# A change to a kernel

A Trainium2 kernel in raw Bass. Each change is traced through the code before it is run; then its result is given, and at the end why.

## The inputs

From the reference program:

~~~python
D_MODEL = 1024
BATCH = 1
SEQ = 512
DEPTH = 2
HEAD_DIM = 64
A_GROUPS = ((128, 1), (512, 4), (2048, 16))
A_HEADS_PER_GROUP = 4
A_N_GROUPS = len(A_GROUPS)
A_WIDTH = A_N_GROUPS * A_HEADS_PER_GROUP * HEAD_DIM
A_OUT = A_HEADS_PER_GROUP * HEAD_DIM
BLK = 128
B_CHUNK = 128
B_GROUPS = 4
B_WIDTH = 512
B_GROUP_DIM = B_WIDTH // B_GROUPS
C_WINDOWS = (2, 4, 8, 16)
C_GROUPS = len(C_WINDOWS)
C_WIDTH = 512
C_GROUP_DIM = C_WIDTH // C_GROUPS
N_BRANCH = 3
D_FF = 2816
EPS = 1e-6
Q_OFF = 0
K_OFF = Q_OFF + A_WIDTH
V_OFF = K_OFF + A_WIDTH
UB_OFF = V_OFF + A_WIDTH
VB_OFF = UB_OFF + B_WIDTH
C_OFF = VB_OFF + B_WIDTH
G_OFF = C_OFF + C_WIDTH
IN_WIDTH = G_OFF + N_BRANCH * D_MODEL
kernel_name = "hybrid_dilated_gmlp_pool_macaron"
_drawn_inputs = setup_inputs
def setup_inputs(seed: int = 0) -> dict:
    key = jax.random.key(seed)
    ks = jax.random.split(key, 32)
    f32 = jnp.float32
    nrm = lambda k, shape, fan_in: jax.random.normal(k, shape, f32) * (fan_in ** -0.5)
    gain = lambda k, shape: 1.0 + 0.05 * jax.random.normal(k, shape, f32)
    small = lambda k, shape: 0.01 * jax.random.normal(k, shape, f32)
    L = DEPTH
    return {
        "x": jax.random.normal(ks[0], (BATCH, SEQ, D_MODEL), f32),
        "ffn1_norm": gain(ks[1], (L, D_MODEL)),
        "ffn1_w_gate": nrm(ks[2], (L, D_MODEL, D_FF), D_MODEL),
        "ffn1_w_up": nrm(ks[3], (L, D_MODEL, D_FF), D_MODEL),
        "ffn1_w_down": nrm(ks[4], (L, D_FF, D_MODEL), D_FF),
        "mix_norm": gain(ks[5], (L, D_MODEL)),
        "w_in": nrm(ks[6], (L, D_MODEL, IN_WIDTH), D_MODEL),
        "b_gate": small(ks[7], (L, N_BRANCH * D_MODEL)),
        "b_ln_g": gain(ks[8], (L, B_WIDTH)),
        "b_ln_b": small(ks[9], (L, B_WIDTH)),
        "b_w_s": nrm(ks[10], (L, B_GROUPS, B_CHUNK, B_CHUNK), B_CHUNK),
        "b_b_s": gain(ks[11], (L, B_GROUPS, B_CHUNK)),
        "c_w": nrm(ks[12], (L, C_GROUPS, C_GROUP_DIM, C_GROUP_DIM), C_GROUP_DIM),
        "c_scale": gain(ks[13], (L, C_GROUPS, C_GROUP_DIM)),
        "w_proj_a": nrm(ks[14], (L, A_OUT, D_MODEL), A_OUT),
        "w_proj_b": nrm(ks[15], (L, B_WIDTH, D_MODEL), B_WIDTH),
        "w_proj_c": nrm(ks[16], (L, C_WIDTH, D_MODEL), C_WIDTH),
        "w_out": nrm(ks[17], (L, D_MODEL, D_MODEL), D_MODEL),
        "ffn2_norm": gain(ks[18], (L, D_MODEL)),
        "ffn2_w_gate": nrm(ks[19], (L, D_MODEL, D_FF), D_MODEL),
        "ffn2_w_up": nrm(ks[20], (L, D_MODEL, D_FF), D_MODEL),
        "ffn2_w_down": nrm(ks[21], (L, D_FF, D_MODEL), D_FF),
        "final_norm": gain(ks[22], (D_MODEL,)),
    }
def setup_inputs(seed=0):
    import zlib
    import numpy as np
    out = dict(_drawn_inputs(seed))
    spreads = {}
    factors = {'b_gate': 8.0,
     'b_ln_g': 4.196,
     'b_ln_b': 31.628,
     'b_b_s': 2.793,
     'c_scale': 2.969,
     'ffn2_norm': 3.483}
    for name, (base, spread) in spreads.items():
        noise = np.random.default_rng([zlib.crc32(name.encode()), seed]).standard_normal(out[name].shape)
        drawn = base * np.exp(spread * noise) if base else spread * noise
        out[name] = __import__('jax').numpy.asarray(drawn.astype(out[name].dtype))
    for name, factor in factors.items():
        out[name] = (out[name] * factor).astype(out[name].dtype)
    return out
~~~

## The kernel

This version passes the check below. Parts that the changes do not touch are left out, as marked.

~~~python
from contextlib import ExitStack, contextmanager
import concourse.bass as bass
from concourse import mybir
F32 = mybir.dt.float32
F32R = mybir.dt.float32r
BF16 = mybir.dt.bfloat16
I32 = mybir.dt.int32
ALU = mybir.AluOpType
ACT = mybir.ActivationFunctionType
P = 128
EPS = 1e-6
HEAD_DIM = 64
# ... lines 13 to 15 left out
RES = 4
# ... lines 17 to 20 left out
UNIT_K = 8
UNIT_N = 256
class Count:
    def __init__(self, start=0):
        self.base, self.local, self.outer = start, 0, []
    def next(self, n=1):
        self.local += n
        return self.base + self.local
    def now(self, more=0):
        return self.base + (self.local + more)
# ... lines 31 to 46 left out
def trunk(nc, x, ffn1_norm, ffn1_w_gate, ffn1_w_up, ffn1_w_down, mix_norm, w_in, b_gate, b_ln_g,
# ... lines 48 to 50 left out
    S = x.shape[1]
    KD = D // P
# ... lines 53 to 56 left out
    A_OUT = HEADS * HEAD_DIM
    A_WIDTH = GROUPS * A_OUT
# ... lines 59 to 65 left out
    NEAR = 3 * P
# ... lines 67 to 70 left out
    PART_AT = (0, 10, 22)
    DOWN_K = [(2 * p0, 2 * p1) for p0, p1 in PART_PAIRS]
    HALF = x.shape[1] // 2
    KH = KD // 2
    Q = KH * P
    T1_, T3_, T2_, T4_, B11_, B21_, B22_ = (i * Q for i in range(7))
    A11_, A12_, A22_, S1_, S2_, S3_, S4_ = range(7)
# ... lines 78 to 80 left out
    with ExitStack() as ctx:
# ... lines 82 to 84 left out
        KB_ = 1024
# ... lines 86 to 92 left out
        acc = at("acc", 98 * KB_, S)
        wide = at("wide", 100 * KB_, 5 * S)
        gs, us = wide[:, S:3 * S], wide[:, 3 * S:5 * S]
# ... lines 96 to 99 left out
        acc_hi = at("acc_hi", 178 * KB_, S, F32R)
# ... lines 101 to 103 left out
        M = 118 * KB_
        act_hi = at("act_hi", M, UNIT_K * S, F32R)
        act_lo = at("act_lo", M + 16 * KB_, UNIT_K * S, F32R)
        s_hi = at("s_hi", M + 32 * KB_, 7 * KH * HALF, F32R)
        s_lo = at("s_lo", M + 60 * KB_, 7 * KH * HALF, F32R)
        s_sum = at("s_sum", M + 60 * KB_, 7 * KH * HALF)
        raw7 = at("raw7", 16 * KB_, UNIT_K * UNIT_N)
        hi_d = at("hi_d", 32 * KB_, UNIT_K * UNIT_N, F32R)
        raw7_lo = at("raw7_lo", 16 * KB_, UNIT_K * UNIT_N, F32R)
        raw_lo = [at(f"raw_lo{s}", (48 + 8 * s) * KB_, UNIT_K * UNIT_N, F32R) for s in range(2)]
        hi7_0 = at("hi7_0", 32 * KB_, 7 * Q, F32R)
        T7_AT = [(24, 64 + 16 * a, 72 + 16 * a) for a in range(2)]
# ... lines 116 to 123 stand in the diff
        x_out = at("x_out", M, TILES * D)
        vb = at("vb", M, TILES * BW)
        w_s = at("w_s", M + 8 * KB_, KB * CHUNK)
        bias_s = at("bias_s", M + 10 * KB_, KB * CHUNK)
# ... lines 128 to 136 left out
        vT = [at("vT0", M + 20 * KB_, 2 * S), at("vT1", M + 36 * KB_, 2 * S), us]
# ... lines 138 to 169 left out
        psum = [ctx.enter_context(nc.psum_tensor(f"psum{s}", [P, 2 * S], F32)) for s in range(2)]
        side = [ctx.enter_context(nc.psum_tensor(f"side{s}", [P, 2 * S], F32)) for s in range(2)]
        def sem(name):
            return ctx.enter_context(nc.semaphore(name))
# ... lines 174 to 191 left out
        unit_done = sem("unit_done")
        half_done = sem("half_done")
        scored_b = sem("scored_b")
        evacuated = [sem(f"evacuated{s}") for s in range(2)]
        side_done = [sem(f"side_done{s}") for s in range(2)]
        side_evacuated = [sem(f"side_evacuated{s}") for s in range(2)]
# ... lines 198 to 207 left out
        silu_made = sem("silu_made")
        act_made = sem("act_made")
        act_hi_made = sem("act_hi_made")
        act_ready = sem("act_ready")
# ... lines 212 to 231 left out
        merged_hi_made = sem("merged_hi_made")
        merged_ready = sem("merged_ready")
        dve_step = sem("dve_step")
        turned = sem("turned")
# ... lines 236 to 242 stand in the diff
        s_hi_made = sem("s_hi_made")
        s_ready = sem("s_ready")
        block = ctx.enter_context(nc.Block())
        PHASE = 6 * 2 * 3 * KD
# ... lines 247 to 255 left out
        def buffers7(n, s0):
            i = index7(n)
            return ((raw7, raw[1 - s0], raw[s0])[i % 3], (raw7_lo, raw_lo[1 - s0], raw_lo[s0])[i % 3],
                    t7_sum[s0][i % 3], t7_lo[s0][i % 3], (hi7_0, hi7_1[s0])[i % 2])
        def home_d(d, w):
            return w, w_hi[w] if d else hi_d, w_lo[w]
        def blocks(t):
            return t[:, :].rearrange("p (h k c n) -> p h k c n", h=2, k=KH, c=2)
# ... lines 264 to 268 left out
        def _(sp):
# ... lines 270 to 277 left out
            for vec in (ffn1_norm, final_norm, mix_norm, ffn2_norm, b_gate, c_scale):
# ... lines 279 to 284 left out
                sp.dma_start(vectors[row:row + src.shape[0], :], src).then_inc(gains_loaded if vec is ffn1_norm else vectors_loaded, 16)
# ... lines 286 to 288 left out
            def load(parts):
# ... lines 290 to 292 left out
                dst = raw[slot][:, 0:UNIT_K * n].rearrange("p (k n) -> p k n", n=n)
                for c, src in reversed(list(enumerate(parts))):
                    w = src.shape[2]
                    sp.dma_start(dst[:, 0:src.shape[1], c * w:(c + 1) * w], src).then_inc(raw_loaded[slot], 16)
# ... lines 297 to 301 left out
            def load7(src, i):
                dst = load7.dst[i % 3]
                sp.dma_start(dst[:, 0:src.shape[1] * UNIT_N].rearrange("p (k n) -> p k n", n=UNIT_N), src).then_inc(loaded7[i % 3], 16)
            def load_ffn(layer, w_gate, w_up, w_down, opened):
                s0 = 1 - load.slot if opened else load.slot
# ... lines 307 to 310 left out
                def done(n):
                    sp.wait_ge(unit_done, g0 + n + 3)
# ... lines 313 to 317 left out
                for b, (p0, p1) in enumerate(PART_PAIRS):
# ... lines 319 to 331 left out
                    for d in range(D_PAIRS):
# ... lines 333 to 341 left out
                        else:
                            r = home_d(d, load.slot)[0]
                            dst = raw[r][:, 0:(k1 - k0) * UNIT_N].rearrange("p (k n) -> p k n", n=UNIT_N)
                            sp.dma_start(dst, src).then_inc(raw_loaded[r], 16)
# ... lines 346 to 382 left out
        def _(pool):
# ... lines 384 to 422 left out
            for layer in range(DEPTH):
                pool.wait_ge(side_evacuated[1], 4 + layer * 4 + (2 * layer + 1) * (PART_PAIRS[2][1] - PART_PAIRS[1][0]))
# ... lines 425 to 427 left out
        def _(pe):
# ... lines 429 to 432 left out
            def begin(s):
                pe.wait_ge(evacuated[s], counts[f"ev{s}"].next())
                return psum[s]
            def begin_side(s):
                pe.wait_ge(side_evacuated[s], counts[f"sv{s}"].next())
                return side[s]
            def unit():
                pe.wait_ge(split_made, counts["unit"].next())
                slot = pe_slot[0]
                pe_slot[0] = 1 - slot
                return w_hi[slot], w_lo[slot]
# ... lines 444 to 472 left out
            def norm_sums(by_token):
                first = counts["acc"].now() == 0
                pe.wait_ge(acc_ready, counts["acc"].next(1 + KD))
                o = begin_side(0)
                if first:
                    mm = nc.tensor.matmul(o[:, 0:S], ones[:, :], acc[:, :], start=True, stop=True)
                else:
                    pe.wait_ge(acc_split, counts["acc_split"].next())
                    nc.tensor.matmul(o[:, 0:S], ones_r[:, :], acc_hi[:, :], start=True, stop=False)
# ... lines 482 to 485 left out
            def token_sums(o, at_col):
                for t in range(TILES):
                    mm = nc.tensor.matmul(o[:, at_col + t:at_col + t + 1], acc[:, t * P:(t + 1) * P], ones[:, 0:1],
                                          start=True, stop=True)
                return mm
# ... lines 491 to 502 stand in the diff
                o, o2 = begin(s), begin_side(s)
                _, w_lo_, _, t, hi = buffers7(n, s0)
                m = counts["unit7"].now()
                counts["unit7"].next()
                def w(at_col):
                    return lambda k: hi[:, at_col + k * P:at_col + (k + 1) * P]
                def t_lo(at_col):
                    return lambda k: t[:, at_col + k * P:at_col + (k + 1) * P]
# ... lines 511 to 526 stand in the diff
                columns(o, unit(), h_hi, h_lo, range(KD), True, True,
                        pause=lambda: norm_sums(False)).then_inc(unit_done, 1)
                for n in range(2, 2 * PART_PAIRS[0][1]):
                    columns(begin(n % 2), unit(), h_hi, h_lo, range(KD), True, True).then_inc(unit_done, 1)
                for b, (p0, p1) in enumerate(PART_PAIRS):
                    if b == 1:
                        pe.wait_ge(s_ready, counts["s"].next())
                    if b > 0:
                        for n in range(PART_AT[b], PART_AT[b] + 2 * (p1 - p0)):
                            unit7(n, s0)
                    def need_act(k):
                        if k % 2 == 0:
                            pe.wait_ge(act_ready, counts["act"].next())
                    for d in range(D_PAIRS):
                        o = begin(d % 2)
                        whi, wlo = unit()
                        if d == 0 and b > 0:
                            whi, wlo = home_d(d, s0)[1:]
                        ks = range(2 * (p1 - p0))
                        columns(o, (whi, wlo), act_hi, act_lo, ks, True, True, need=need_act if d == 0 else None,
                                halves=b == len(PART_PAIRS) - 1).then_inc(unit_done, 1)
# ... lines 548 to 561 left out
            nc.tensor.transpose(psum[0][:, 0:GAINS], vectors[0:GAINS, :], ident[0:GAINS, 0:GAINS]).then_inc(vectors_turned, 1)
# ... lines 563 to 583 left out
            mm.then_inc(unit_done, 1)
            pe.wait_ge(vectors_loaded, 16 * 5)
            nc.tensor.transpose(begin_side(1)[:, 0:N_VEC], vectors[0:N_VEC, :], ident[0:N_VEC, 0:N_VEC]).then_inc(vectors_turned, 1)
            for layer in range(DEPTH):
                ffn()
                o = begin(0)
                columns(o, unit(), h_hi, h_lo, range(KD), True, True, need=need_h).then_inc(unit_done, 1)
                norm_sums(True)
                pe.wait_ge(head_made, counts["head"].now(1))
# ... lines 593 to 598 left out
                columns(o, unit(), h_hi, h_lo, range(KD), True, True).then_inc(unit_done, 1)
# ... lines 600 to 607 left out
                for u in range(2):
                    o = begin(u)
                    columns(o, unit(), h_hi, h_lo, range(KD), True, True).then_inc(unit_done, 1)
                    pool_out(u)
                def rows(s, n):
# ... lines 613 to 621 left out
                    mm.then_inc(unit_done, 1)
# ... lines 623 to 631 left out
                def turn_values(u):
                    pe.wait_ge(evacuated[u % 2], counts[f"ev{u % 2}"].now(1))
# ... lines 634 to 641 left out
                for u in range(GROUPS):
                    columns(begin(u % 2), unit(), h_hi, h_lo, range(KD), True, True).then_inc(unit_done, 1)
# ... lines 644 to 649 left out
                for s in (1, 0):
                    columns(begin(s), unit(), h_hi, h_lo, range(KD), True, True).then_inc(unit_done, 1)
# ... lines 652 to 676 left out
                def score_pair(n):
# ... lines 678 to 688 left out
                    for g in range(1, GROUPS):
                        q, k = g * S + r * P, (GROUPS + g) * S + r * P
                        col = NEAR + (g - 1) * P
# ... lines 692 to 710 left out
                def value_pair(n):
# ... lines 712 to 717 left out
                    for m, (g, t, c0, q0, q1) in enumerate(parts):
                        for b in range(2):
                            col = t * A_WIDTH + g * A_OUT + (2 * jp + b) * HEAD_DIM
# ... lines 721 to 733 left out
                def project(last_head=False):
# ... lines 735 to 738 left out
                    columns(begin(1), unit(), yc_hi, yc_lo, range(KB), True, True).then_inc(unit_done, 1)
                pe.wait_ge(y_ready, counts["y"].next(2))
                project(True)
                with rounds(pe, D_PAIRS - 1, counts, unit=6, ev0=3, ev1=3):
                    for s in (0, 1, 0):
                        columns(begin(s), unit(), h_hi, h_lo, range(KD), True, True).then_inc(unit_done, 1)
                    project()
                counts["merged"].next(D_PAIRS)
                def need_merged(k):
                    if k % 2 == 0:
                        pe.wait_ge(merged_ready, counts["merged"].now(k // 2 + 1 - D_PAIRS))
                for s in OUT_BANKS:
                    o = begin(s) if s < 2 else begin_side(0)
                    columns(o, unit(), m_hi, m_lo, range(KD), True, True, need=need_merged).then_inc(unit_done, 1)
# ... lines 753 to 765 left out
            pe.wait_ge(acc_ready, counts["acc"].next(1 + KD))
            token_sums(psum[1], SUMS_AT).then_inc(sums_made, 1)
# ... lines 768 to 773 left out
        def _(act):
# ... lines 775 to 778 left out
            def split(k=UNIT_K, n=UNIT_N, parts=1):
# ... lines 780 to 782 left out
                act.wait_ge(unit_done, counts["unit"].now(2))
                nc.scalar.activation(w_hi[s][:, 0:k * n], raw[s][:, 0:k * n], ACT.Copy).then_inc(hi_made, 1)
            def taken(s):
                if s < 2:
                    act.wait_ge(evacuated[s], counts[f"ev{s}"].next())
                else:
                    act.wait_ge(side_evacuated[s - 2], counts[f"se{s - 2}"].next())
# ... lines 790 to 798 left out
            def residual(gain, d, s):
# ... lines 800 to 802 left out
                if d == D_PAIRS - 1:
                    norms[0] += 1
                    act.wait_ge(acc_ready, norms[0] * (1 + KD))
                    nc.scalar.activation(acc_hi[:, :], acc[:, :], ACT.Copy).then_inc(acc_hi_made, 1)
            def last_residual(d, s):
                if d == D_PAIRS - 1:
                    act.wait_ge(x_half, 1)
                    nc.scalar.activation(us[:, 0:S], xT[:, 2 * d * S:(2 * d + 1) * S], ACT.Square).then_inc(sq_made, 1)
                    taken(s)
                    nc.scalar.activation(us[:, S:2 * S], xT[:, (2 * d + 1) * S:(2 * d + 2) * S], ACT.Square).then_inc(sq_made, 1)
# ... lines 813 to 815 left out
            def root(cols=None):
                counts["sd0"].next()
                act.wait_ge(side_evacuated[0], counts["se0"].next())
# ... lines 819 to 825 left out
            def ffn(layer, gain, last):
                g0 = counts["unit"].now()
                s0 = 1 - slot[0] if last else slot[0]
                def sums_hi(made, which):
                    act.wait_ge(s_made, counts["s"].now(made))
                    for q in which:
                        a = slice(q * KH * HALF, (q + 1) * KH * HALF)
                        nc.scalar.activation(s_hi[:, a], s_sum[:, a], ACT.Copy).then_inc(s_hi_made, 1)
                def silu():
                    nc.scalar.activation(gs[:, :], gs[:, :], ACT.Silu).then_inc(silu_made, 1)
                def inner(i):
# ... lines 837 to 844 left out
                    act.wait_ge(evacuated[0], counts["ev0"].next())
# ... lines 846 to 849 left out
                def inner_hi(i):
                    act.wait_ge(act_made, counts["act"].next())
                    nc.scalar.activation(pair(act_hi, i), us[:, :], ACT.Copy).then_inc(act_hi_made, 1)
                def done(n):
                    act.wait_ge(unit_done, g0 + n + 3)
                def hi(dst, src):
                    nc.scalar.activation(dst, src, ACT.Copy).then_inc(hi_made, 1)
                def hi_b1(n):
                    w_raw, w_lo_, t, t_lo, w = buffers7(n, s0)
                    i = index7(n) % 3
                    act.wait_ge(loaded7[i], counts[f"l{i}"].next(16))
                    hi(w[:, B11_:B11_ + 2 * Q].rearrange("p (h k n) -> p h k n", h=2, n=P), blocks(w_raw)[:, :, :, 0, :])
                def hi_t123(n):
                    w_raw, w_lo_, t, t_lo, w = buffers7(n, s0)
                    act.wait_ge(t_made, counts["t"].next())
                    hi(w[:, 0:3 * Q], t[:, 0:3 * Q])
                def hi_rest(n):
                    w_raw, w_lo_, t, t_lo, w = buffers7(n, s0)
# ... lines 868 to 876 stand in the diff
                    r, w, _ = home_d(d, slot[0])
                    slot[0] = 1 - slot[0]
                    if d == 1:
                        act.wait_ge(loaded7[0], counts["l0"].next(16))
                    else:
                        act.wait_ge(raw_loaded[r], counts[f"raw{r}"].next(16))
                    act.wait_ge(unit_done, counts["unit"].now(2))
# ... lines 884 to 888 left out
                for b, (p0, p1) in enumerate(PART_PAIRS):
                    n0, k = PART_AT[b], 2 * (p1 - p0)
                    if b > 0:
                        for n in range(n0, n0 + k):
                            m = counts["unit7"].now()
                            counts["unit7"].next()
# ... lines 895 to 921 stand in the diff
                        end = d == D_PAIRS - 1
                        if not end:
                            split_d(k, d + 1) if b > 0 else split(k)
                            if b == 0 and d < 2:
                                sums_hi(2 + d, HI_ORDER[2:4] if d == 0 else HI_ORDER[4:7])
                        elif not final:
                            hi_b1(n0 + k + D_PAIRS)
                            hi_t123(n0 + k + D_PAIRS)
                            hi_rest(n0 + k + D_PAIRS)
                        elif not last or layer < DEPTH - 1:
                            split()
                        counts["unit"].next()
                        if not final:
                            counts[f"ev{d % 2}"].next()
                        elif last and layer == DEPTH - 1:
# ... lines 937 to 949 left out
            nc.scalar.activation(table[:, 0:GAINS], psum[0][:, 0:GAINS], ACT.Copy).then_inc(table_made, 1)
# ... lines 951 to 957 left out
            def first_weights(q):
                a = slice(q * 2 * UNIT_N, (q + 1) * 2 * UNIT_N)
                act.wait_ge(first_loaded[q], 16)
                nc.scalar.activation(w_hi[0][:, a], raw[0][:, a], ACT.Copy).then_inc(first_hi, 1)
            def keep(d, taken_):
                act.wait_ge(first_h, 2 * d + 2)
                nc.scalar.activation(pair(xT, d), X_IN[d][:, :], ACT.Copy).then_inc(taken_, 1)
# ... lines 965 to 985 left out
            nc.scalar.activation(table[:, GAINS:N_VEC], side[1][:, GAINS:N_VEC], ACT.Copy).then_inc(side_evacuated[1], 1)
            act.wait_ge(side_evacuated[1], counts["se1"].next())
            for layer in range(DEPTH):
# ... lines 989 to 1000 left out
                nc.scalar.activation(w_sT[:, :], side[1][:, 0:KB * P], ACT.Copy).then_inc(side_evacuated[1], 1)
# ... lines 1002 to 1012 left out
                for u in range(2):
                    step()
                    act.wait_ge(evacuated[u], counts[f"ev{u}"].next())
# ... lines 1016 to 1018 left out
                for u in range(2):
                    step()
                    act.wait_ge(unit_done, counts["unit"].now(2))
# ... lines 1022 to 1025 left out
                    mm.then_inc(evacuated[u], 1)
                    counts[f"ev{u}"].next()
                def gating_hi(s):
                    act.wait_ge(yb_made, counts["yb"].next())
                    nc.scalar.activation(pair(yb_hi, s), gs[:, :], ACT.Copy).then_inc(yb_hi_made, 1)
                act.wait_ge(ln_var_made, counts["ln"].next())
                nc.scalar.activation(ln_rs, ln_rs, ACT.Sqrt).then_inc(ln_std_made, 1)
                def take_values(u):
                    s = V_SIDES[u]
                    act.wait_ge(side_done[s], counts[f"sd{s}"].next())
                    nc.scalar.activation(
                        v[:, :].rearrange("p (r n) -> p r n", r=RES)[:, :, u * UNIT_N:(u + 1) * UNIT_N],
                        side[s][:, :].rearrange("p (r n) -> p r n", r=RES), ACT.Copy).then_inc(side_evacuated[s], 1)
                    if s == 0:
                        counts["se0"].next()
                for u in range(GROUPS):
                    step(parts=1 if u < GROUPS - 1 else 2)
                    counts[f"ev{u % 2}"].next()
                take_values(0)
                counts["sd0"].next()
                counts["se0"].next()
                gating_hi(0)
                step(parts=2)
                counts["ev1"].next()
# ... lines 1050 to 1052 left out
                counts["ev0"].next()
                take_values(2)
                step(n=P)
                step(parts=2)
                counts["ev1"].next()
                counts["sd0"].next(PAIRS)
                counts["se0"].next(ATT)
                counts["sd1"].next()
                def head_hi(n):
                    jp, r = divmod(n, RES)
                    act.wait_ge(head_done, counts["head"].next(2))
                    dst = ya_hi[:, jp * S:(jp + 1) * S].rearrange("p (i r) -> p r i", r=RES)[:, r, :]
                    nc.scalar.activation(dst, side[1][:, KEYS:KEYS + P], ACT.Copy).then_inc(ya_hi_made, 1)
                def sigmoids(g, s, col):
                    act.wait_ge(evacuated[s], counts[f"ev{s}"].next())
                    for c in range(2):
                        mm = nc.scalar.activation(gate[g][:, c * S:(c + 1) * S], gate[g][:, c * S:(c + 1) * S], ACT.Sigmoid,
                                                  bias=table[:, bass.ds(col + (g * KD + c), 1)])
# ... lines 1071 to 1075 left out
                def take_turned():
                    act.wait_ge(pT_written, counts["pT_written"].next())
                    nc.scalar.activation(pT[0][:, :], side[1][:, 0:KEYS], ACT.Copy).then_inc(pT_made, 1)
                    act.wait_ge(pT_written, counts["pT_written"].next())
                    nc.scalar.activation(pT[1][:, :], side[0][:, 0:KEYS], ACT.Copy).then_inc(side_evacuated[0], 1)
# ... lines 1081 to 1104 left out
                def project(d, col):
# ... lines 1106 to 1112 left out
                    nc.scalar.activation(pair(m_hi, d), gate[0][:, :], ACT.Copy).then_inc(merged_hi_made, 1)
                project(0, bias_col)
                with rounds(act, D_PAIRS - 1, counts, unit=6, raw0=48, raw1=48, ev0=3, ev1=3, merged=1) as i:
                    col = bias_col + i * 2 + 2
                    for g in range(3):
                        step(KB if g == 2 else UNIT_K)
                        if g < 2:
                            sigmoids(g, g % 2, col)
                    project(i + 1, col)
# ... lines 1122 to 1125 left out
            act.wait_ge(evacuated[1], counts["ev1"].next())
            nc.scalar.activation(norm_cols, norm_cols, ACT.Sqrt).then_inc(std_made, 1)
            act.wait_ge(rstd_made, 1 + 3 * DEPTH)
            for n, (t, c0, c1) in enumerate(OUT_ACT):
                act.wait_ge(turned, D_PAIRS + t + 1)
                nc.scalar.activation(x_out[:, t * D + c0:t * D + c1], (side + psum)[t][:, c0:c1], ACT.Copy,
                                     scale=norm_cols[:, t:t + 1]).then_inc(out_made[1], 1)
                act.wait_ge(out_made[1], n + 1)
                act.dma_start(out[0, t * P:(t + 1) * P, c0:c1], x_out[:, t * D + c0:t * D + c1]).then_inc(stored, 16)
        @block.vector
        def _(dve):
# ... lines 1137 to 1143 stand in the diff
                ins.then_inc(side_evacuated[s], 1)
                return counts[f"se{s}"].next()
            def chain(ins):
                ins.then_inc(dve_step, 1)
                dve.wait_ge(dve_step, counts["step"].next())
# ... lines 1149 to 1155 left out
            def step(k=UNIT_K, n=UNIT_N):
                split(k, n)
                done()
            def done():
                dve.wait_ge(unit_done, counts["unit"].next() + 2)
            def evac(s, ins):
                ins.then_inc(evacuated[s], 1)
                return counts[f"ev{s}"].next()
# ... lines 1164 to 1168 left out
            def residual(scale, gain, d, s):
# ... lines 1170 to 1172 left out
                if d == D_PAIRS - 1:
                    dve.wait_ge(acc_hi_made, counts["acc_hi"].next())
                    nc.vector.tensor_tensor(acc_lo[:, :], acc[:, :], acc_hi[:, :].bitcast(F32), ALU.subtract).then_inc(acc_split, 1)
            def last_residual(scale, d, s):
                if d == D_PAIRS - 1:
                    for c in range(2):
# ... lines 1179 to 1183 left out
                        i_ = nc.vector.scalar_tensor_tensor(x_, src, scale, x_, ALU.mult, ALU.add)
                        if c == 0:
                            i_.then_inc(x_half, 1)
                    dve.wait_ge(evacuated[s], evac(s, i_))
                    for c in range(2):
                        dve.wait_ge(sq_made, counts["sq"].next())
                        dve.wait_ge(acc_ready, counts["acc"].now())
                        nc.vector.tensor_tensor(acc[:, :], acc[:, :], us[:, c * S:(c + 1) * S], ALU.add).then_inc(acc_ready, 1)
# ... lines 1192 to 1199 left out
            def take(scale, d, s):
# ... lines 1201 to 1203 left out
                else:
                    i_ = nc.vector.scalar_tensor_tensor(x_, src, scale, x_, ALU.mult, ALU.add)
                if s < 2:
                    v_ = evac(s, i_)
                    dve.wait_ge(evacuated[s], v_)
                else:
                    v_ = side_out(s - 2, i_)
                    dve.wait_ge(side_evacuated[s - 2], v_)
            def input_lo(gain, d):
                dve.wait_ge(h_hi_made, counts["h_hi"].next())
                for c in range(2):
                    a = bass.ds(d * (2 * S) + c * S, S)
                    i_ = nc.vector.scalar_tensor_tensor(h_lo[:, a], xT[:, a], table[:, bass.ds(gain + 2 * d + c, 1)],
                                                        h_hi[:, a].bitcast(F32), ALU.mult, ALU.subtract)
                i_.then_inc(h_ready, 1)
            def add_squares(sq):
                dve.wait_ge(sq_made, counts["sq"].next())
                for c in range(2):
                    dve.wait_ge(acc_ready, counts["acc"].now())
                    nc.vector.tensor_tensor(acc[:, :], acc[:, :], sq[:, c * S:(c + 1) * S], ALU.add).then_inc(acc_ready, 1)
                    counts["acc"].next()
            def clear_acc():
                nc.vector.memset(acc[:, :], 0.0).then_inc(acc_ready, 1)
# ... lines 1227 to 1237 left out
            def ffn(layer, own, gain, last):
                g0 = counts["unit"].now()
                s0 = 1 - slot[0] if last else slot[0]
                def normalise_input(ks):
                    s_ = s_sum[:, :].rearrange("p (q k t) -> p q k t", q=7, k=KH)
                    for k in ks:
                        dst = s_[:, A11_:S4_ + 1:S4_ - A11_, k, :] if k < KH else s_[:, A12_:A22_ + 1, k - KH, :]
                        i_ = nc.vector.scalar_tensor_tensor(dst, xT[:, k * S:(k + 1) * S].rearrange("p (h t) -> p h t", h=2),
# ... lines 1246 to 1256 left out
                def sums_lo(which):
                    for q in which:
                        dve.wait_ge(s_hi_made, counts["s_hi"].next())
                        a = slice(q * KH * HALF, (q + 1) * KH * HALF)
                        i_ = nc.vector.tensor_tensor(s_lo[:, a], s_sum[:, a], s_hi[:, a].bitcast(F32), ALU.subtract)
                    return i_
                def while_up(i):
                    if i == 1:
                        normalise_input(range(KH))
                    elif i == 2:
                        sums_a()
                        nc.vector.memset(small[:, 126:127], 0.0).then_inc(s_made, 1)
                def behind_pair(i):
                    if i == 1:
                        normalise_input(range(KH, KD)).then_inc(s_made, 1)
                        dve.wait_ge(s_made, layer * 6 + (3 if last else 0) + 1)
                def act_lo_part(i):
# ... lines 1274 to 1279 stand in the diff
                        split()
                    if first:
                        split()
                        inverse_root(False)
                    done()
                    evac(0, scaled(two(gs[:, :]), 0))
                    if not first:
                        split(UNIT_K if i < PART_PAIRS[0][1] - 1 else DOWN_K[0][1])
                    while_up(i)
                    done()
                    v_ = evac(1, scaled(two(us[:, :]), 1))
# ... lines 1291 to 1299 stand in the diff
                    b = blocks(w_raw)
                    chain(nc.vector.tensor_tensor(t[:, 0:2 * Q].rearrange("p (h k n) -> p h k n", h=2, n=P), b[:, :, :, 1, :],
                                                  b[:, 0].rearrange("p k c n -> p c k n"), ALU.subtract))
# ... lines 1303 to 1308 stand in the diff
                    w_raw, w_lo_, t, t_lo, w = buffers7(n, s0)
                    dve.wait_ge(hi_made, counts["hi"].next())
                    nc.vector.tensor_tensor(blocks(w_lo_)[:, :, :, 0, :], blocks(w_raw)[:, :, :, 0, :], w[:, B11_:B11_ + 2 * Q].bitcast(F32)
                                            .rearrange("p (h k n) -> p h k n", h=2, n=P), ALU.subtract).then_inc(part_made, 1)
                    dve.wait_ge(hi_made, counts["hi"].next())
                    nc.vector.tensor_tensor(t_lo[:, 0:3 * Q], t[:, 0:3 * Q], w[:, 0:3 * Q].bitcast(F32),
                                            ALU.subtract).then_inc(part_made, 1)
                def lo_rest(n):
                    w_raw, w_lo_, t, t_lo, w = buffers7(n, s0)
                    dve.wait_ge(hi_made, counts["hi"].next())
                    nc.vector.tensor_tensor(t_lo[:, T4_:T4_ + Q], t[:, T4_:T4_ + Q], w[:, T4_:T4_ + Q].bitcast(F32),
                                            ALU.subtract).then_inc(part_made, 1)
                    dve.wait_ge(hi_made, counts["hi"].next())
                    nc.vector.tensor_tensor(blocks(w_lo_)[:, 1, :, 1, :], blocks(w_raw)[:, 1, :, 1, :], tile7(w, B22_).bitcast(F32), ALU.subtract).then_inc(split_made, 1)
                def split_d(k, d):
                    r, w, lo = home_d(d, slot[0])
                    slot[0] = 1 - slot[0]
                    dve.wait_ge(hi_made, counts["hi"].next())
                    a = slice(0, k * UNIT_N)
                    nc.vector.tensor_tensor(lo[:, a], (raw7 if d == 1 else raw[r])[:, a], w[:, a].bitcast(F32),
# ... lines 1329 to 1366 stand in the diff
                    n0, k = PART_AT[b], 2 * (p1 - p0)
# ... lines 1368 to 1375 stand in the diff
                        clear_acc()
                    for d in range(D_PAIRS):
                        end = d == D_PAIRS - 1
                        if not end:
                            split_d(k, d + 1) if b > 0 else split(k)
                        elif not final:
                            lo_first(n0 + k + D_PAIRS)
                            lo_rest(n0 + k + D_PAIRS)
                        elif not last or layer < DEPTH - 1:
# ... lines 1385 to 1389 left out
                        elif b == 0 and d == 1:
                            sums_lo(HI_ORDER[2:5])
                        elif b == 0 and d == 2:
# ... lines 1393 to 1415 left out
            def first_input(k):
# ... lines 1417 to 1419 left out
                nc.vector.scalar_tensor_tensor(h_lo[:, a], X_IN[d][:, c * S:(c + 1) * S], table[:, T_FFN1 + k:T_FFN1 + k + 1],
                                               h_hi[:, a].bitcast(F32), ALU.mult, ALU.subtract).then_inc(first_h, 1)
# ... lines 1422 to 1450 left out
            nc.vector.tensor_tensor(acc[:, :], total[:, 0:S], total[:, S:2 * S],
                                    ALU.add).then_inc(acc_ready, 1 + KD)
            counts["acc"].next(1 + KD)
            for layer in range(DEPTH):
                ffn(layer, layer * KD + T_FFN1, layer * KD + T_MIX, False)
                def pool_sums(g):
# ... lines 1457 to 1466 left out
                    nc.vector.scalar_tensor_tensor(c[:, PAD + w - 1:CP], cur[:, PAD + w - 1:CP], 1.0 / w,
                                                   c[:, PAD + w - 1:CP], ALU.mult, ALU.subtract).then_inc(pooled, 1)
                    dve.wait_ge(pooled, counts["pooled"].next())
                def yc_lo_part(s):
                    dve.wait_ge(yc_hi_made, counts["yc_hi"].next())
                    for c in range(2):
                        g = 2 * s + c
                        i_ = nc.vector.scalar_tensor_tensor(yc_lo[:, g * S:(g + 1) * S], side[s][:, c * S:(c + 1) * S],
# ... lines 1475 to 1477 left out
                for u in range(2):
# ... lines 1479 to 1487 left out
                    v_ = evac(u, scaled(c2, u))
                    dve.wait_ge(evacuated[u], v_)
# ... lines 1490 to 1529 left out
                def gating(s):
# ... lines 1531 to 1534 left out
                    v_ = side_out(s, nc.vector.tensor_tensor(
# ... lines 1536 to 1545 left out
                def take_values(u):
# ... lines 1547 to 1549 left out
                    for c in range(2):
                        i_ = nc.vector.tensor_tensor(
# ... lines 1552 to 1600 left out
                def score_max(n):
                    dve.wait_ge(side_done[0], counts["side0"].next())
                    nc.vector.memset(small[:, 126:127], 0.0)
                    v_ = side_out(0, masked_max(n, 0, side[0]))
# ... lines 1605 to 1609 left out
                    v_ = evac(1, masked_max(n, 1, psum[1]))
# ... lines 1611 to 1652 left out
                def project(d):
# ... lines 1654 to 1657 left out
                    v_ = evac(0, nc.vector.tensor_tensor(gate[0][:, :], gate[0][:, :], psum[0][:, :], ALU.mult))
# ... lines 1659 to 1663 left out
                    v_ = evac(1, nc.vector.tensor_tensor(gate[2][:, :], gate[2][:, :], psum[1][:, :], ALU.mult))
# ... lines 1665 to 1710 left out
~~~

## The check

Each version is built for the chip and then run in the instruction-level simulator with its race detector on. The run must end, and the outputs must be finite and agree with the reference within bounds. A version can fail by a data race, a semaphore race, a deadlock, NaN or inf, wrong values, a read of memory that it has not written, or a refusal by the build. The simulator fills memory that was never written with NaN and refuses most reads of bytes that still belong to an earlier tile.

## Change 1, to the kernel above

~~~diff
--- before.py
+++ after.py
@@ -116,8 +116,7 @@
         t7_sum = [[at(f"t7_sum{a}{i}", T7_AT[a][i] * KB_, 4 * Q) for i in range(3)] for a in range(2)]
         t7_lo = [[at(f"t7_lo{a}{i}", T7_AT[a][i] * KB_, 4 * Q, F32R) for i in range(3)] for a in range(2)]
         hi7_1 = [at(f"hi7_1{a}", (80 - 16 * a) * KB_, 7 * Q, F32R) for a in range(2)]
-        u2, p1_copy = wide[:, 0:HALF], wide[:, HALF:2 * HALF]
-        u34 = acc
+        p1_copy, u2, p5_copy = wide[:, 0:HALF], wide[:, HALF:2 * HALF], acc[:, 0:HALF]
         x_in = at("x_in", M, TILES * D)
         vectors = at("vectors", M + 16 * KB_, P)
         squares = [at(f"squares{d}", M + (20 + 4 * d) * KB_, 2 * S) for d in range(D_PAIRS)]
@@ -236,7 +235,8 @@
         out_made = [sem(f"out_made_{e}") for e in ("dve", "act")]
         loaded7 = [sem(f"loaded7_{i}") for i in range(3)]
         t_made = sem("t_made")
-        p1_copied = sem("p1_copied")
+        product_copied = sem("product_copied")
+        corner_made = sem("corner_made")
         part_made = sem("part_made")
         product_done = sem("product_done")
         s_made = sem("s_made")
@@ -491,12 +491,12 @@
             def open_ffn():
                 o = begin(0)
                 columns(o, unit(), h_hi, h_lo, range(KD), True, True, need=need_h).then_inc(unit_done, 1)
-            def product(o, col, x, w_h, w_l):
+            def product(o, col, x, w_h, w_l, add=False):
                 for k in range(KH):
                     b = slice((x * KH + k) * HALF, (x * KH + k + 1) * HALF)
                     for n, (l, r) in enumerate(((w_h, s_hi), (w_h, s_lo), (w_l, s_hi))):
-                        mm = nc.tensor.matmul(o[:, col:col + HALF], l(k), r[:, b], start=k == 0 and n == 0,
-                                              stop=k == KH - 1 and n == 2)
+                        mm = nc.tensor.matmul(o[:, col:col + HALF], l(k), r[:, b], start=not add and k == 0 and n == 0,
+                                              stop=k == KH - 1 and n == 2, skip_group_check=True)
                 return mm
             def unit7(n, s0):
                 s = n % 2
@@ -511,16 +511,20 @@
                 def b_lo(h, c):
                     return lambda k: w_lo_[:, ((h * KH + k) * 2 + c) * P:((h * KH + k) * 2 + c + 1) * P]
                 pe.wait_ge(part_made, 3 * m + 1)
-                product(o2, 2 * HALF, A11_, w(B11_), b_lo(0, 0)).then_inc(product_done, 1)
-                product(o, HALF, A12_, w(B21_), b_lo(1, 0)).then_inc(product_done, 1)
+                product(o, 0, A11_, w(B11_), b_lo(0, 0)).then_inc(product_done, 1)
                 pe.wait_ge(part_made, 3 * m + 2)
-                product(o, 0, S2_, w(T2_), t_lo(T2_)).then_inc(product_done, 1)
-                product(o, 2 * HALF, S3_, w(T3_), t_lo(T3_)).then_inc(product_done, 1)
-                product(o, 3 * HALF, S1_, w(T1_), t_lo(T1_)).then_inc(product_done, 1)
+                product(o2, 2 * HALF, S1_, w(T1_), t_lo(T1_)).then_inc(product_done, 1)
+                pe.wait_ge(product_copied, 3 * m + 1)
+                product(o, 0, S2_, w(T2_), t_lo(T2_), add=True).then_inc(product_done, 1)
+                product(o2, 0, A12_, w(B21_), b_lo(1, 0)).then_inc(product_done, 1)
+                pe.wait_ge(product_copied, 3 * m + 2)
+                product(o, 0, S3_, w(T3_), t_lo(T3_), add=True).then_inc(product_done, 1)
+                unit()
+                pe.wait_ge(product_copied, 3 * m + 3)
+                product(o2, 2 * HALF, S4_, w(B22_), b_lo(1, 1), add=True).then_inc(product_done, 1)
                 pe.wait_ge(part_made, 3 * m + 3)
-                product(o2, 0, A22_, w(T4_), t_lo(T4_)).then_inc(product_done, 1)
-                unit()
-                product(o2, HALF, S4_, w(B22_), b_lo(1, 1)).then_inc(unit_done, 1)
+                pe.wait_ge(corner_made, m + 1)
+                product(o, 0, A22_, w(T4_), t_lo(T4_), add=True).then_inc(unit_done, 1)
             def ffn():
                 s0 = 1 - pe_slot[0]
                 o = begin(1)
@@ -868,9 +872,18 @@
                     act.wait_ge(t_made, counts["t"].next())
                     hi(w[:, T4_:T4_ + Q], t[:, T4_:T4_ + Q])
                     hi(tile7(w, B22_), blocks(w_raw)[:, 1, :, 1, :])
+                def copy_product(to, from_, products):
+                    act.wait_ge(product_done, products)
+                    nc.scalar.activation(to, from_, ACT.Copy).then_inc(product_copied, 1)
+                def take_last(n):
+                    done(n)
+                    t, f = (us, ACT.Copy) if n % 2 else (gs, ACT.Silu)
+                    nc.scalar.activation(t[:, HALF:2 * HALF], psum[n % 2][:, 0:HALF], f).then_inc(evacuated[n % 2], 1)
+                    counts[f"ev{n % 2}"].next()
+                def silu_rest():
+                    nc.scalar.activation(gs[:, 0:HALF], gs[:, 0:HALF], ACT.Silu)
+                    nc.scalar.activation(gs[:, 2 * HALF:], gs[:, 2 * HALF:], ACT.Silu).then_inc(silu_made, 1)
                 def up_hi(i):
-                    counts["ev1"].next()
-                    counts["se1"].next()
                     act.wait_ge(act_made, counts["act"].next())
                     nc.scalar.activation(pair(act_hi, i), us[:, :], ACT.Copy).then_inc(act_hi_made, 1)
                 def split_d(k, d):
@@ -895,27 +908,30 @@
                             if n == n0:
                                 done(n - 1)
                                 hi_b1(n + 1)
+                            else:
+                                take_last(n - 1)
+                                act.wait_ge(side_evacuated[1 - n % 2], counts[f"se{1 - n % 2}"].next())
+                                if n % 2:
+                                    silu_rest()
+                            copy_product(p1_copy, psum[n % 2][:, 0:HALF], 6 * m + 1)
+                            if n == n0:
                                 hi_t123(n + 1)
-                            elif n % 2:
-                                counts["ev0"].next()
-                                act.wait_ge(side_evacuated[0], counts["se0"].next())
-                                silu()
-                            else:
+                            elif n % 2 == 0:
                                 up_hi((n - n0) // 2 - 1)
-                            act.wait_ge(product_done, 6 * m + 1)
-                            nc.scalar.activation(p1_copy, side[n % 2][:, S:S + HALF], ACT.Copy).then_inc(p1_copied, 1)
+                            copy_product(u2, psum[n % 2][:, 0:HALF], 6 * m + 3)
+                            copy_product(p5_copy, side[n % 2][:, 2 * HALF:3 * HALF], 6 * m + 2)
                             if n < n0 + k - 1:
-                                if n > n0:
-                                    done(n - 1)
                                 hi_rest(n + 1)
                             else:
                                 split_d(k, 0)
                             if n < n0 + k - 2:
-                                act.wait_ge(product_done, 6 * m + 2)
+                                act.wait_ge(product_done, 6 * m + 4)
                                 hi_b1(n + 2)
                                 act.wait_ge(product_done, 6 * m + 5)
                                 hi_t123(n + 2)
                             counts["unit"].next()
+                        take_last(n0 + k - 1)
+                        counts["se1"].next()
                         up_hi(p1 - p0 - 1)
                     final = b == len(PART_PAIRS) - 1
                     for d in range(D_PAIRS):
@@ -1137,7 +1153,7 @@
             counts = {k: Count() for k in ("unit", "hi", "step", "h_hi", "sq", "acc", "side0", "side1", "std", "rstd",
                                            "silu", "act_hi", "gelu", "ln_std", "yc_hi", "yb_hi", "exp",
                                            "head", "gate", "merged", "pooled", "y", "half", "scored_b", "unit7",
-                                           "l0", "l1", "l2", "s_hi", "t", "acc_hi")}
+                                           "l0", "l1", "l2", "s_hi", "t", "acc_hi", "act", "act_lo")}
             counts |= {k: Count(1) for k in ("ev0", "ev1", "se0", "se1")}
             slot = [0]
             def side_out(s, ins):
@@ -1274,6 +1290,7 @@
                     dve.wait_ge(act_hi_made, counts["act_hi"].next())
                     nc.vector.tensor_tensor(pair(act_lo, i), us[:, :], pair(act_hi, i).bitcast(F32),
                                             ALU.subtract).then_inc(act_ready, 1)
+                    counts["act_lo"].next()
                 def inner(i):
                     first = i == 0
                     if not (first and not last):
@@ -1291,9 +1308,13 @@
                     dve.wait_ge(evacuated[1], v_)
                     dve.wait_ge(silu_made, counts["silu"].next())
                     nc.vector.tensor_tensor(us[:, :], us[:, :], gs[:, :], ALU.mult).then_inc(act_made, 1)
+                    counts["act"].next()
                     act_lo_part(i)
                     behind_pair(i)
                 def t_sums(n):
+                    t_sums_first(n)
+                    t_sum_last(n)
+                def t_sums_first(n):
                     w_raw, w_lo_, t, t_lo, w = buffers7(n, s0)
                     i = index7(n) % 3
                     dve.wait_ge(loaded7[i], counts[f"l{i}"].next(16))
@@ -1303,6 +1324,9 @@
                     i_ = nc.vector.tensor_tensor(tile7(t, T2_), tile7(t, T3_), b[:, 0, :, 0, :], ALU.add)
                     i_.then_inc(t_made, 1)
                     dve.wait_ge(t_made, counts["t"].next())
+                def t_sum_last(n):
+                    w_raw, w_lo_, t, t_lo, w = buffers7(n, s0)
+                    b = blocks(w_raw)
                     nc.vector.tensor_tensor(tile7(t, T4_), b[:, 1, :, 0, :], tile7(t, T2_), ALU.subtract).then_inc(t_made, 1)
                     dve.wait_ge(t_made, counts["t"].next())
                 def lo_first(n):
@@ -1329,38 +1353,45 @@
                                             ALU.subtract).then_inc(split_made, 1)
                     if d == 1:
                         counts["l0"].next(16)
-                def two_halves(t):
-                    return t.rearrange("p (h t) -> p h t", h=2)
-                def twice(t):
-                    return t.unsqueeze(1).broadcast_to([P, 2, HALF])
-                def unit7(b, n, n0, k, pending):
+                def two_blocks(t):
+                    return t.rearrange("p (q t) -> p q t", t=HALF)[:, 0:3:2, :]
+                def times_gate():
+                    dve.wait_ge(evacuated[1], counts["ev1"].now())
+                    dve.wait_ge(side_evacuated[1], counts["se1"].now())
+                    dve.wait_ge(silu_made, counts["silu"].next())
+                    nc.vector.tensor_tensor(us[:, :], us[:, :], gs[:, :], ALU.mult).then_inc(act_made, 1)
+                    counts["act"].next()
+                def unit7(n, n0, k, pending):
                     s = n % 2
                     m = counts["unit7"].now()
                     counts["unit7"].next()
                     dst = us if s else gs
+                    if pending is not None:
+                        times_gate()
                     if n < n0 + k - 1:
                         lo_first(n + 1)
                     else:
                         split_d(k, 0)
-                    dve.wait_ge(product_done, 6 * m + 3)
-                    dve.wait_ge(p1_copied, m + 1)
-                    chain(nc.vector.tensor_tensor(wide[:, :].rearrange("p (q t) -> p q t", t=HALF)[:, 0:3 + 4 * s:2 + 4 * s, :],
-                                                  two_halves(psum[s][:, 0:S]), twice(p1_copy), ALU.add))
+                    if n > n0:
+                        done()
+                    if n < n0 + k - 2:
+                        t_sums_first(n + 2)
+                    dve.wait_ge(product_done, 6 * m + 5)
+                    dve.wait_ge(product_copied, 3 * m + 3)
+                    dve.wait_ge(act_made, counts["act"].now())
+                    dve.wait_ge(act_ready, counts["act_lo"].now())
+                    nc.vector.tensor_tensor(dst[:, 3 * HALF:], psum[s][:, 0:HALF], p5_copy, ALU.add).then_inc(corner_made, 1)
+                    counts[f"ev{s}"].next()
+                    if n < n0 + k - 2:
+                        t_sum_last(n + 2)
                     if n < n0 + k - 1:
                         lo_rest(n + 1)
-                    dve.wait_ge(product_done, 6 * m + 5)
-                    chain(nc.vector.tensor_tensor(two_halves(u34[:, :]), two_halves(psum[s][:, S:2 * S]), twice(u2), ALU.add))
-                    evac(s, nc.vector.tensor_tensor(dst[:, 3 * HALF:], psum[s][:, 3 * HALF:], u34[:, 0:HALF], ALU.add))
+                    dve.wait_ge(product_done, 6 * m + 6)
+                    side_out(s, nc.vector.tensor_tensor(two_blocks(dst), two_blocks(side[s][:, :]), two_halves(wide[:, 0:S]), ALU.add))
                     if pending is not None:
                         act_lo_part(pending)
-                    if n < n0 + k - 2:
-                        t_sums(n + 2)
-                    done()
-                    v_ = side_out(s, nc.vector.tensor_tensor(dst[:, HALF:3 * HALF], side[s][:, 0:S], u34[:, :], ALU.add))
-                    if s == 1:
-                        dve.wait_ge(side_evacuated[1], v_)
-                        dve.wait_ge(silu_made, counts["silu"].next())
-                        nc.vector.tensor_tensor(us[:, :], us[:, :], gs[:, :], ALU.mult).then_inc(act_made, 1)
+                def two_halves(t):
+                    return t.rearrange("p (h t) -> p h t", h=2)
                 for i in range(PART_PAIRS[0][1]):
                     inner(i)
                 for b, (p0, p1) in enumerate(PART_PAIRS):
@@ -1368,8 +1399,10 @@
                     if b > 0:
                         pending = None
                         for n in range(n0, n0 + k):
-                            unit7(b, n, n0, k, pending)
+                            unit7(n, n0, k, pending)
                             pending = (n - n0) // 2 if n % 2 else None
+                        done()
+                        times_gate()
                         act_lo_part(p1 - p0 - 1)
                     final = b == len(PART_PAIRS) - 1
                     if final:
~~~

### Trace

1. Hunks in order.
 - Buffers: `p1_copy` = wide[0:HALF], `u2` = wide[HALF:2·HALF], `p5_copy` = acc[0:HALF]. `u34` goes.
 - Semaphores: `product_copied` (3 per unit) and `corner_made` (1 per unit) replace `p1_copied`.
 - PE: `product` gets `add`. The seven products are reordered into psum[s] bank 0 and both banks of side[s].
 - ACT: `copy_product`, `take_last` and `silu_rest` are new; `up_hi` loses two counts.
 - DVE: counters "act" and "act_lo" are new; `t_sums` is split; `unit7` is rewritten; `done` and `times_gate` follow the last unit.

2. Algebra. T4 is B21−T2, so its product is added. psum[s] col 0 holds P1=A11·B11, then +S2·T2=U2, then +S3·T3=U3, then +A22·T4=C21. side col 0 is A12·B21. side col 512 is S1·T1=P5, then +S4·B22. The corner is U3+P5, as before. `two_blocks` gives side block 0 + P1 = C11 and side block 2 + U2 = P5+S4·B22+U2 = C12. Destination blocks 0, 1, 2, 3 receive C11, C21, C12, C22. The removed code put U3+T4-product at HALF and U4+B22-product at 2·HALF. The values match.

3. Do the start flags clear a live sum? The Trainium skill's PSUM page says a starting matmul clears the bits of its whole 2 KiB bank. HALF is 256, so side col 512 is byte 2048, bank 1, and the A12·B21 start at col 0 clears only bank 0. P5's bits in bank 1 survive for the later `add=True`. psum[s] has one start per unit. Closed.

4. Are the product counts right? The increments are P1=1, S1=2, S2=3, A12=4, S3=5, S4=6; the last product takes `unit_done`. ACT waits 6m+1 for P1, 6m+3 for U2 and 6m+2 for P5, and copies in that order. PE waits 3m+1 before S2, 3m+2 before S3 and 3m+3 before S4. No copied value is overwritten early. While ACT reads side bank 1, PE writes side bank 0 or psum, another bank.

5. Corner: DVE waits 6m+5 and 3m+3, reads psum bank 0 and increments `corner_made`; PE waits m+1 before A22·T4. S4 may run beside it, but in side bank 1. `side_out` waits 6m+6 and reads side while PE is in psum. `take_last` waits `done(n)`, after the last write. No bank is shared at once.

6. Reuse of hi buffers. Unit n+2 shares unit n's hi buffer. `hi_b1(n+2)` overwrites B11 and B21, products 1 and 4, and waits 6m+4. `hi_t123(n+2)` overwrites T1, T3, T2, products 2, 5, 3, and waits 6m+5. `hi_rest(n+1)` overwrites T4 and B22 of unit n−1; `take_last(n-1)` waited for that unit, and at n0 the explicit `done(n - 1)` did. Closed.

7. `t_sums_first(n+2)` writes the t buffer of unit n−1, since there are three. For n>n0 `done()` stands just before it; at n0 the earlier down units are finished. T4 reads raw B21 and T2 in `t_sum_last(n+2)` of unit n, before `lo_first(n+2)` in unit n+1 overwrites them in place. `t_made` still gets two increments per unit, in the order ACT uses them.

8. gs and us. For n=11: ACT takes unit 10's C21 through Silu into gs[HALF:2·HALF], waits side_evacuated[0], then applies Silu to block 0 and blocks 2, 3. Block 3 came from the corner, which precedes `unit_done`. No block gets Silu twice. For n=12: ACT copies C21 of unit 11 to us; `times_gate` waits evacuated[1], side_evacuated[1] and `silu_made`, so all of us and gs is ready. The corner of unit 12 writes gs only after `act_made`; that of unit 13 writes us after `act_ready` for pair 0. ACT's later write to us in `take_last(13)` follows `unit_done`, hence `corner_made`, hence that `act_ready` wait. Closed.

9. p1_copy, u2 and p5_copy reuse. ACT waits side_evacuated of unit n−1 before the new p1_copy, so the C11/C12 addition has finished reading. acc[0:HALF] is rewritten after `take_last(n-1)`, which the corner precedes. The first write of acc follows product 2, behind the PE's `norm_sums` read and its `acc_split` wait. `clear_acc` comes after `done()`. For wide, earlier readers in part 0 are partly left out; the old code already wrote both halves there.

10. Shared `evacuated[s]`: ACT increments it for unit7, DVE elsewhere in the FFN. Every PE `begin(s)` waits for the full count before psum[s] is reused, so a later DVE increment follows ACT's. Per part, with k=8, ACT counts ev0 4, ev1 4, se0 4, se1 3+1. DVE counts ev at each corner and se in `side_out`. They agree. DVE `done` runs 7+1 times, as 8 before.

11. Can it deadlock? PE unit n now needs the corner, which follows `lo_first(n+1)`, `done` for n−1 and `t_sums_first(n+2)`. `lo_first(n+1)` needs ACT work at the end of unit n−1, whose waits include products 4 and 5 of n−1 and `t_made` from DVE unit n−1, ahead of its corner. At n0, `hi_t123(n0+1)` stands after only the P1 copy. `side_out(n-1)` needs `lo_rest(n)`, fed by `hi_rest(n)` before ACT enters unit n. In the last unit (17), DVE's `split_d` waits for ACT's, which needs copies that PE reaches without a corner. `t_sums_first(n+2)` also needs load n+2, into the slot of unit n−1; `done(n-1)` suffices for that slot, but the SP waits are left out. No visible cycle.

12. Does the earlier `side_out` mislead another waiter? It used to follow `done()`. Pool waits for side_evacuated[1] ≥ 12 in layer 0. Start-up reaches 3, and eight odd units give 11, so the threshold appears to lie one mixer evacuation later (w_sT), past the last product. Pool's body is left out. DVE and ACT themselves wait for the last unit.

13. Legality: each new DVE tensor_tensor has one PSUM input and fp32 operands; ACT reads PSUM and writes SBUF. `skip_group_check` is the only new keyword and matches the reopened groups.

14. Weighing: no certain fault appears. The riskiest access is the last product's write to psum bank 0 beside the corner read, closed by `pe.wait_ge(corner_made, m + 1)`. What remains is the unseen load gating and Pool's wait. The forecast is a pass.

Verdict before the run: it passes the check (chance of passing: 80 in 100).

### Result

The version failed with a data race.

~~~text
RaceCondition: Single-core race (core 0)
WRITE(wide_60) without proper synchronization with prior op READ(wide_60) which is DVE instruction #648, but this WRITE is only synchronized with DVE instructions through #644.
Prior Instruction I-18127 : DVE TensorTensor wait:S[product_done]>=108 out=[dt.float32@wide_60_set+1536:[[2560, 128], [512, 2], [1, 256]]] in=[dt.float32@side1_set:[[1024, 128], [512, 2], [1, 256]], dt.float32@wide_60_set:[[2560, 128], [1, 512]]] op=AluOpType.add  update:S[side_evacuated1]++1
Current Instruction I-15326 : ACT Activation wait:S[product_done]>=109 out=[dt.float32@wide_60_set:[[2560, 128], [1, 256]]] in=[dt.float32@psum0_set:[[1024, 128], [1, 256]], 0, 1, 0] func=ActivationFunctionType.Copy  update:S[product_copied]++1
~~~

## Trying a fix

The prior read is DVE's `side_out` of unit m=17 (n=11, 6·17+6=108), adding `p1_copy` and `u2` from `wide`. The unsynchronized write is ACT's P1 copy for m=18 (6·18+1=109). Counting back from #648 past two `lo_rest` subtractions and `t_sum_last` gives #644, the corner, known through `take_last(11)`. So the new `side_evacuated[1 - n % 2]` wait adds nothing. In the second FFN, ACT's "se1" is stale: `take_values` increments `side_evacuated[1]` when s is 1 but counts only "se0"; other mixer counts are likely missing too. The removed code advanced "se1" here without waiting. ACT needs an event after the addition with an exact count. `act_made` supplies it: `times_gate` follows `side_out(11)` on DVE. Guessing the hidden deficit would be less safe. The odd branch's "se0" wait is the old one.

~~~diff
--- before.py
+++ after.py
@@ -911,12 +911,13 @@
                             else:
                                 take_last(n - 1)
-                                act.wait_ge(side_evacuated[1 - n % 2], counts[f"se{1 - n % 2}"].next())
                                 if n % 2:
+                                    act.wait_ge(side_evacuated[0], counts["se0"].next())
                                     silu_rest()
+                                else:
+                                    counts["se1"].next()
+                                    up_hi((n - n0) // 2 - 1)
                             copy_product(p1_copy, psum[n % 2][:, 0:HALF], 6 * m + 1)
                             if n == n0:
                                 hi_t123(n + 1)
-                            elif n % 2 == 0:
-                                up_hi((n - n0) // 2 - 1)
                             copy_product(u2, psum[n % 2][:, 0:HALF], 6 * m + 3)
                             copy_product(p5_copy, side[n % 2][:, 2 * HALF:3 * HALF], 6 * m + 2)
~~~

For even n, `up_hi` now waits for the pair's `act_made` before P1 is copied, so the preceding C11/C12 addition has finished. DVE reaches `times_gate` first in unit n, needing only `take_last(n - 1)`, the earlier `silu_made` and the addition, so no cycle appears. `take_last` also places the `act_hi` write behind the earlier down products. Totals are unchanged. DVE's own "se1" count and left-out load waits remain the risk; a pass is more likely. Chance of passing: 83 in 100.

The patched version passed the check.

The pass confirms that waiting for `act_made` before the even P1 copy supplies the missing order; it does not count the mixer. That `take_values` raises `side_evacuated[1]` at all rests on `V_SIDES`, which is left out. The patch cures the fault, though the copy now also waits for `times_gate` and follows the `act_hi` copy, giving up that overlap. ACT's "se1" stays stale and could be mended in the mixer. The patched version was not run on a chip.

## Why change 1 failed

A wait for at least a count orders only what its value covers, so a stale value is already reached and holds nothing back. That the value was too low follows from the message: the exact count would have covered DVE instruction #648. The mixer lines that would show the whole deficit are partly left out. Before the change ACT did not wait on its `se1` in these FFN lines: at even n, `up_hi` and its `act_made` wait stood before the P1 copy, behind DVE's reads. The page "Trainium Architecture — The Big Picture" of the Trainium skill says engines synchronize only through semaphores, so a chip can overwrite P1 before it is added; not run.

The trace in hindsight. Step 9 is the false one: "ACT waits side_evacuated of unit n−1 before the new p1_copy, so the C11/C12 addition has finished reading." It fails at even n in the second FFN. It took the wait for correct without computing its value after the mixer. Step 10 counted one part only ("They agree") and never carried `se1` into the second FFN.

Step 12 held the evidence and used it only for Pool. Pool's threshold `4 + layer * 4 + (2 * layer + 1) * (PART_PAIRS[2][1] - PART_PAIRS[1][0])` is 12 for layer 0 and 32 for layer 1. Of the 20 between, two FFNs give 16, which leaves 4 for the mixer. ACT's `se0` is advanced in the printed mixer (`counts["se0"].next(ATT)`), while no printed mixer line advances `se1`, although the `w_sT` copy increments `side_evacuated[1]`.

Step 14 is wrong to name only the load gating and Pool's wait as what remains: the `se1` wait remained as well.

The diff also moved `up_hi`, with its `act_made` wait, behind the P1 copy, which step 9 did not list. The patched version puts it back in front.

To carry over. When a change first waits on a counter that an engine only advanced before, compute that engine's count across every phase that raises the semaphore, into the second use of the loop. When a block with a wait moves behind a write, find what now protects that write.
